# A change to a kernel

A Trainium2 kernel in Tile. Each change is traced through the code before it is run; then its result is given, and at the end why.

## The inputs

From the reference program:

~~~python
D_MODEL = 1024
BATCH = 1
SEQ = 128
DEPTH = 2
DEC_BATCH = 1
DEC_SEQ = 1024
PAST_LEN = 256
F32 = jnp.float32
GRID_W = 64
N_HEADS = 8
N_KV = 2
HEAD_DIM = 64
Q_GROUP = N_HEADS // N_KV
ATT_WIDTH = N_HEADS * HEAD_DIM
KV_WIDTH = N_KV * HEAD_DIM
ROPE_AXIS_DIM = HEAD_DIM // 2
ROPE_THETA = 10000.0
Q_BLOCK = 128
SC_WIDTH = D_MODEL - ATT_WIDTH
CONV_WIDTH = 3
C_HEADS = 8
C_DK = D_MODEL // C_HEADS
C_DV = D_MODEL // C_HEADS
C_WIDTH = C_HEADS * C_DK
CHUNK = 32
D_FF = 2816
N_ATTN_LAYERS = (DEPTH + 1) // 2
N_REC_LAYERS = DEPTH // 2
EVEN_IN_WIDTH = ATT_WIDTH + 2 * KV_WIDTH + 3 * SC_WIDTH
EVEN_SPLITS = (ATT_WIDTH, ATT_WIDTH + KV_WIDTH, ATT_WIDTH + 2 * KV_WIDTH,
               ATT_WIDTH + 2 * KV_WIDTH + SC_WIDTH, ATT_WIDTH + 2 * KV_WIDTH + 2 * SC_WIDTH)
ALPHA = (2 * DEPTH) ** 0.25
BETA = (8 * DEPTH) ** -0.25
EPS = 1e-6
kernel_name = 'hybrid_diffusion_prefix_trunk_step'
_drawn_inputs = setup_inputs
def setup_inputs(seed: int = 0) -> dict:
    key = jax.random.key(seed)
    ks = jax.random.split(key, 25)
    def nrm(idx, shape, scale):
        return jax.random.normal(ks[idx], shape, F32) * scale
    d_in = D_MODEL ** -0.5
    return {
        'x_prompt': nrm(0, (BATCH, SEQ, D_MODEL), 1.0),
        'x_sample': nrm(1, (DEC_BATCH, DEC_SEQ, D_MODEL), 1.0),
        'cache_k': nrm(2, (DEC_BATCH, N_ATTN_LAYERS, PAST_LEN, N_KV, HEAD_DIM), 1.0),
        'cache_v': nrm(3, (DEC_BATCH, N_ATTN_LAYERS, PAST_LEN, N_KV, HEAD_DIM), 1.0),
        'state_hgrn': nrm(4, (DEC_BATCH, N_REC_LAYERS, 2, C_HEADS, C_DK, C_DV), 0.5),
        'c': nrm(5, (DEC_BATCH, D_MODEL), 1.0),
        'c_ctx': nrm(6, (D_MODEL,), 1.0),
        'w_mod': nrm(7, (DEPTH, D_MODEL, 6 * D_MODEL), 0.5 * d_in),
        'b_mod': nrm(8, (DEPTH, 6 * D_MODEL), 0.02),
        'ln1_g': 1.0 + nrm(9, (DEPTH, D_MODEL), 0.02),
        'ln1_b': nrm(10, (DEPTH, D_MODEL), 0.02),
        'ln2_g': 1.0 + nrm(11, (DEPTH, D_MODEL), 0.02),
        'ln2_b': nrm(12, (DEPTH, D_MODEL), 0.02),
        'attn_w_in': nrm(13, (N_ATTN_LAYERS, D_MODEL, EVEN_IN_WIDTH), d_in),
        'attn_q_gain': 1.0 + nrm(14, (N_ATTN_LAYERS, HEAD_DIM), 0.02),
        'attn_k_gain': 1.0 + nrm(15, (N_ATTN_LAYERS, HEAD_DIM), 0.02),
        'sconv_w': nrm(16, (N_ATTN_LAYERS, CONV_WIDTH, SC_WIDTH), CONV_WIDTH ** -0.5),
        'attn_w_out': nrm(17, (N_ATTN_LAYERS, ATT_WIDTH + SC_WIDTH, D_MODEL), (ATT_WIDTH + SC_WIDTH) ** -0.5 * BETA),
        'hgrn_w_in': nrm(18, (N_REC_LAYERS, D_MODEL, 5 * C_WIDTH), d_in),
        'hgrn_lb_logits': nrm(19, (DEPTH, 2, C_WIDTH), 0.5),
        'hgrn_norm_g': 1.0 + nrm(20, (N_REC_LAYERS, C_DV), 0.02),
        'hgrn_w_out': nrm(21, (N_REC_LAYERS, C_WIDTH, D_MODEL), C_WIDTH ** -0.5 * BETA),
        'ffn_w_up': nrm(22, (DEPTH, D_MODEL, 2 * D_FF), d_in),
        'ffn_conv_w': nrm(23, (DEPTH, CONV_WIDTH, 2 * D_FF), CONV_WIDTH ** -0.5),
        'ffn_w_down': nrm(24, (DEPTH, D_FF, D_MODEL), D_FF ** -0.5 * BETA),
    }
def setup_inputs(seed=0):
    import zlib
    import numpy as np
    out = dict(_drawn_inputs(seed))
    spreads = {}
    factors = {'cache_k': 8.0,
     'cache_v': 8.0,
     'state_hgrn': 8.0,
     'attn_q_gain': 8.0,
     'attn_k_gain': 9.023,
     'hgrn_norm_g': 48.764}
    for name, (base, spread) in spreads.items():
        noise = np.random.default_rng([zlib.crc32(name.encode()), seed]).standard_normal(out[name].shape)
        drawn = base * np.exp(spread * noise) if base else spread * noise
        out[name] = jnp.asarray(drawn.astype(out[name].dtype))
    for name, factor in factors.items():
        out[name] = (out[name] * factor).astype(out[name].dtype)
    return out
~~~

## The kernel

This version passes the check below. Parts that the changes do not touch are left out, as marked.

~~~python
from contextlib import ExitStack
import numpy as np
import concourse.bass as bass
import concourse.tile as tile
from concourse import mybir
from concourse.masks import make_identity
F32 = mybir.dt.float32
F32R = mybir.dt.float32r
U8 = mybir.dt.uint8
I32 = mybir.dt.int32
AF = mybir.ActivationFunctionType
ALU = mybir.AluOpType
# ... lines 13 to 17 left out
D = 1024
KT = 8
NT = 9
NTOK = 1152
FF = 2816
NF = 22
# ... lines 24 to 28 left out
PW = 1160
# ... lines 30 to 39 left out
FGROUPS = [[0, 1], [2, 3, 4, 5], [6, 7, 8, 9], [10, 11, 12, 13], [14, 15, 16, 17], [18, 19, 20, 21]]
# ... lines 41 to 46 left out
FILL = {"arrays": 2, "level": 4, "state": 2, "out": 4}
# ... lines 48 to 55 left out
def build(tc, ins, outs, consts):
# ... lines 57 to 61 left out
    hp = ctx.enter_context(tc.tile_pool(name="hp", reuse_waits="tile", bufs=1))
    dp = ctx.enter_context(tc.tile_pool(name="dp", bufs=1, space=bass.MemoryType.DRAM))
# ... lines 64 to 195 left out
    def ln_stats(z, small, two=False):
        st = small.tile([P, 2, 6], F32, tag="bst", bufs=3, name="bst")
        mv = small.tile([P, 4], F32, tag="bmv", bufs=3, name="bmv")
        for hf in range(2):
            nc.vector.bn_stats(st[:, hf, :], z[:, hf * 512:(hf + 1) * 512])
# ... lines 201 to 381 left out
    mod_todo = [(0, f0) for f0 in range(2048, 6144, 512)] + [(1, 0)]
# ... lines 383 to 502 left out
    with ExitStack() as st:
# ... lines 504 to 507 left out
        for j in range(4):
# ... lines 509 to 513 left out
            mod_chunk(*mod_todo.pop(0), pd, "d")
# ... lines 515 to 522 left out
            if j < 3:
                mod_chunk(*mod_todo.pop(0), pd, "d")
# ... lines 525 to 531 left out
    with ExitStack() as st:
# ... lines 533 to 543 left out
        steps = pieces
# ... lines 545 to 627 left out
        def flip(i):
            g, kt = steps[i]
# ... lines 630 to 649 left out
        def values(i, now):
            g, kt = steps[i]
# ... lines 652 to 693 left out
        with tc.manual_schedule(engines={ET.PE, ET.Activation}):
            after = None
            PVL = 4
            total = len(steps)
# ... lines 698 to 729 left out
    xd = [dp.tile([NTOK, D], F32, name=f"xd{n}") for n in range(2)]
# ... lines 731 to 743 left out
    def out_projection():
# ... lines 745 to 750 left out
        def w_unit(n):
            hf, kk = n // 4, n % 4
            return wload(w_out[2 * kk * P:2 * (kk + 1) * P, hf * 512:(hf + 1) * 512]
# ... lines 754 to 772 left out
        def products(t, hf):
            o = oidx(t)
            if hf == 0:
                pss[t] = pd.tile([P, 2, 512], F32, tag="d", name="psd")
            for k in range(KT):
                w = units[4 * hf + k // 2]
                mm3(pss[t][:, hf, :], (rhsA[0].k(k, o, P), rhsA[1].k(k, o, P)),
# ... lines 780 to 782 left out
        for t in range(NT - 1, -1, -1):
# ... lines 784 to 788 left out
            for hf in range(t > 5, 2):
                products(t, hf)
# ... lines 791 to 813 left out
    def down_unit(l, u):
        w_dn = ins["ffn_w_down"][l].rearrange("(f p) d -> p f d", p=P)
        f0, hf = (0, u) if u < 2 else (2 + 4 * ((u - 2) // 4) + 2 * (u % 2), (u - 2) // 2 % 2)
        return w_dn[:, f0:f0 + 2, hf * 512:(hf + 1) * 512], 2, 512
    sraws = []
    def ffn_up(l, hT, mod_list, steps, y):
# ... lines 820 to 880 left out
        P0, NP = N0 // 2, NF
        NO = 7 * (NP - P0)
        wts, S, pr = {}, {}, {}
        def pair_raws(p):
            if p < NP:
# ... lines 886 to 939 left out
        for n in range(N0):
            if n == 0:
                for c in (2, 1, 0):
                    todo = steps.get(c - 1, [])
# ... lines 944 to 957 left out
            if n:
                conv(n - 1)
            if n + 3 < N0 + 2:
                raws[n + 3] = wraw(*up_cols(l, n + 3))
            if n + 2 < N0:
                ws[n + 2] = wsplit(*raws.pop(n + 2))
            if n == 0:
                for t in range(NT - 1, -1, -1):
                    nc.sync.dma_start(rows_of(xd[l], t), y[t])
                ypool["st"].close()
            if n == 1:
                fgs.close()
                tps = ExitStack()
                tp = tps.enter_context(tc.tile_pool(name=f"tp{l}", reuse_waits="tile", bufs=1, side="right"))
                for m in (1, 2, 4):
                    ts[m] = [tp.tile([P, 4, HW], F32R, tag=f"T{m}{q}", name=f"T{m}{q}") for q in range(2)]
                ts[3] = [hT[q].halves[0][:, :, HW:2 * HW] for q in range(2)]
                held = tp.tile([P, 4, HW], F32, tag="u", bufs=2, name="held")
            if 1 <= n <= 4:
                sums(n - 1)
        conv_sums(N0 - 1)
        for j in range(4):
            put(3, j, held[:, j, :], nc.gpsimd if j == 1 else nc.vector)
        conv_end(N0 - 1)
        first.close()
        pq = fs.enter_context(tc.tile_pool(name=f"pq{l}", reuse_waits="tile", bufs=4, space=PSUM))
        nc.sync.dma_start(sd[l][P0 - 1], cvs.pop(N0 - 1))
        old = None
        mod = mod_steps(mod_list, fp, lambda: pq.tile([P, 2, 512], F32, tag="q", name="psq")[:, 0, :])
        for p in range(P0, NP):
            last = p == NP - 1
            u = tp.tile([P, 4, HW], F32, tag="u", bufs=2, name="u")
            us = [u[:, 2 * x:2 * x + 2, :] for x in range(2)]
            e1 = fp.tile([P, HW], F32, tag="e1", name="e1")
            for q in range(7):
                o = 7 * (p - P0) + q
                operand(o + 4)
                if last and q == 2:
                    for x in range(2):
                        raws[x] = wraw(*down_unit(l, x))
                if last and q == 2:
                    for f in range(2):
                        raw = tp.tile([P, 4, HW], F32, tag=f"T2{f}", name="sraw").rearrange(
                            "p a b -> p (a b)")[:, :2 * HO]
                        nc.sync.dma_start(raw, sd[l][f][:, :2 * HO])
                        sraws.append(raw)
                if last and q == 4:
                    dws[0] = wsplit(*raws.pop(0))
                if last and q > 4:
                    split_s(l, q - 5, None)
                ps = pq.tile([P, 2, 512], F32, tag="q", name="psq")
                if old and q == 0:
                    old["t2"] = conv_first(p - 1, 1, old["us"][1])
                    conv_rest(p - 1, 1, old["us"][1], old["t2"])
                    old["t1"] = conv_first(p - 1, 0, old["us"][0])
                if old and q == 1:
                    nc.scalar.activation(old["t2"], old["t2"], AF.Silu)
                    conv_rest(p - 1, 0, old["us"][0], old["t1"])
                if old and q == 2:
                    nc.vector.tensor_tensor(old["t1"], old["t1"], old["t2"], op=ALU.mult)
                if old and q == 3:
                    keep(p - 1, old["t1"])
                    if p == P0 + 12:
                        gate_store(l, 5)
                product(o, ps)
                add = nc.vector.tensor_tensor
                b, e = ps[:, :, :HW // 2], two(e1)
                c11, c12, c21, c22 = (two(u[:, x, :]) for x in range(4))
                if q == 0:
                    nc.scalar.activation(e, b, AF.Copy)
                elif q == 1:
                    add(c12, e, b, op=ALU.add)
                elif q == 2:
                    add(c21, c12, b, op=ALU.add)
                elif q == 3:
                    add(c22, c21, b, op=ALU.add)
                    add(c12, c12, b, op=ALU.add)
                elif q == 4:
                    add(c11, e, b, op=ALU.add)
                elif q == 5:
# ... lines 1038 to 1044 stand in the diff
        t2 = conv_first(NP - 1, 1, us[1])
        conv_rest(NP - 1, 1, us[1], t2)
        t1 = conv_first(NP - 1, 0, us[0])
        nc.scalar.activation(t2, t2, AF.Silu)
        conv_rest(NP - 1, 0, us[0], t1)
        dws[1] = wsplit(*raws.pop(1))
        nc.vector.tensor_tensor(t1, t1, t2, op=ALU.mult)
        keep(NP - 1, t1)
        tps.close()
        fs.close()
        open_y(2 + l)
    def sraw(l, f, pool):
        raw = pool.tile([P, 2 * HO], F32, tag="sraw", bufs=2, name="sraw")
        nc.sync.dma_start(raw, sd[l][f][:, :2 * HO])
        return raw
    dws, parts = {}, {}
    def split_s(l, f, dw):
        gi = next(i for i, grp in enumerate(FGROUPS) if f in grp)
        n, a = f - FGROUPS[gi][0], gi % 2
        if n == 0:
            parts[gi] = [Halves([hp.tile([P, 4, PW], F32R, tag=f"h{q}{a}", name=f"s{q}{a}")]) for q in range(2)]
        raw = sraws.pop(0)
        hi, lo = (p.k(n, 0, 2 * HO) for p in parts[gi])
        nc.scalar.activation(hi, raw, AF.Copy)
        nc.vector.tensor_tensor(lo, raw, r32(hi), op=ALU.subtract)
        if dw and f + 2 < NF:
            sraws.append(sraw(l, f + 2, dw))
    def ffn_down(l, xsrc, mod_list, dw, tail, pre):
        with ExitStack() as st:
            lp = st.enter_context(tc.tile_pool(name=f"lp{l}", reuse_waits="tile", bufs=1))
            pl = st.enter_context(tc.tile_pool(name=f"plF{l}", reuse_waits="tile", bufs=2, space=PSUM))
            su = st.enter_context(ExitStack())
            pd = su.enter_context(tc.tile_pool(name=f"pdD{l}", reuse_waits="tile", bufs=6, space=PSUM))
            y = new_y()
            NU = NF
            us, raws = dws, {}
            def split_unit(u):
                us[u] = wsplit(*raws.pop(u), (lp, 3) if u in (5, 6, 7, 8, 12, 13, 14, 18, 19, 20) else None)
            def raw_unit(u):
                if u < NU:
                    raws[u] = wraw(*down_unit(l, u))
            def lbank():
                return pl.tile([P, 512], F32, tag="l", name="psl")
            def x1_tile():
                return lp.tile([P, D], F32, tag="xx", bufs=2, name="x1")
            rows = lp.tile([P, 2, D], F32, name="rows")
            def products(ps, gi, t, units):
                o = oidx(t)
                s, m = parts[gi], len(FGROUPS[gi])
                for n in range(m):
                    w = us[units[n // 2]]
                    mm3(ps, (s[0].k(n, o, P), s[1].k(n, o, P)), (w[0][:, n % 2, :], w[1][:, n % 2, :]),
                        n == 0, n == m - 1)
            later, xxs, gb = [], {}, None
            def x1_pair(n):
                if n < 18:
                    xx = x1_tile()
                    for a in range(2):
                        hf, t = (n + a) // 9, NT - 1 - (n + a) % 9
                        xxs[n + a] = xx[:, a * 512:(a + 1) * 512]
                        nc.sync.dma_start(xxs[n + a], rows_of(xsum, t)[:, hf * 512:(hf + 1) * 512])
            nf = 2
            raw_unit(2)
            raw_unit(3)
            while len(sraws) < 2:
                sraws.append(sraw(l, 2 + len(sraws), dw))
            gb = affine_rows(lp, l, 0)
            nc.scalar.activation(gb, gb, AF.Copy, scale=ALPHA)
            xsum = xh[1]
            def residual_of(t, gb):
                x = x1_tile()
                nc.sync.dma_start(x, rows_of(xsrc, t))
                yield
                yield
                for a, op in enumerate((ALU.mult, ALU.add)):
                    nc.gpsimd.tensor_tensor(x, x, gb[:, a, :], op=op)
                    yield
                yield
                nc.sync.dma_start(rows_of(xsum, t), x)
                yield
            stream = [s for t in range(NT - 1, -1, -1) for s in (residual_of(t, gb),) * 6]
            mod = mod_steps(mod_list, lp, lbank)
            for gi, grp in enumerate(FGROUPS[:-1]):
                for hf in range(2):
                    cols = slice(hf * 512, (hf + 1) * 512)
                    units = [hf] if gi == 0 else [4 * gi - 2 + 2 * hf, 4 * gi - 1 + 2 * hf]
                    nxt = [2, 3] if units == [1] else [] if gi == 0 else [units[0] + 2, units[0] + 3]
                    last = gi == len(FGROUPS) - 2
                    if last and hf:
                        nxt += [units[0] + 4]
                    for t in range(NT - 1, -1, -1):
                        ps = pd.tile([P, 512], F32, tag="d", name="psd")
                        products(ps, gi, t, units)
                        if gi == 0:
                            nc.scalar.activation(y[t][:, cols], ps, AF.Copy)
                        else:
                            nc.vector.tensor_tensor(y[t][:, cols], y[t][:, cols], ps, op=ALU.add)
                        if t in (8, 6, 3) and nxt:
                            u = nxt.pop(0)
                            split_unit(u)
                            raw_unit(u + 2)
                        if t in (7, 5, 4, 2) and nf < FGROUPS[gi + 1][-1] + 1 and (t > 3 or gi == 0):
                            if gi == 0 or nf < FGROUPS[gi + 1][0] + 2 * (hf + 1):
                                split_s(l, nf, dw)
                                nf += 1
                        if gi == 1 and t == 1 and hf == 0:
                            gate_load(l, 5, rows)
                        if gi == len(FGROUPS) - 3 and t == 1 and hf:
# ... lines 1153 to 1159 stand in the diff
                        if last:
                            yy = y[t][:, cols]
                            n = 9 * hf + NT - 1 - t
                            if n % 2 == 0:
                                x1_pair(n + 2)
                            nc.gpsimd.tensor_tensor(yy, yy, rows[:, cond_of(t), cols], op=ALU.mult)
                            later.append((yy, xxs.pop(n)))
                            if len(later) > 2:
                                a, b = later.pop(0)
                                nc.vector.tensor_tensor(a, a, b, op=ALU.add)
            for a, b in later:
                nc.vector.tensor_tensor(a, a, b, op=ALU.add)
            assert next(mod, None) is None
            su.close()
            pw = st.enter_context(tc.tile_pool(name=f"pwF{l}", reuse_waits="tile", bufs=3, space=PSUM))
            gi = len(FGROUPS) - 1
            todo, behind, end = [], [], None
            def settle(t):
                nonlocal behind
                if end:
                    end()
                for f in behind:
                    f()
                behind = tail(t, y, gb, x1_tile, lbank, lp, todo)
            for t in range(NT - 1, -1, -1):
                ps = pw.tile([P, 2, 512], F32, tag="w", name="psw")
                products(ps[:, 0, :], gi, t, [NU - 4, NU - 3])
                if t == NT - 1:
                    split_unit(NU - 1)
                else:
                    settle(t + 1)
                if todo:
                    todo.pop(0)()
                products(ps[:, 1, :], gi, t, [NU - 2, NU - 1])
                if todo:
                    todo.pop(0)()
                p2 = ps.rearrange("p a b -> p (a b)")
                nc.vector.tensor_tensor(p2, p2, rows[:, cond_of(t), :], op=ALU.mult)
                end = ln_sums(y[t], p2, lp)
                if t in pre:
                    pre[t]()
            settle(0)
            for f in behind:
                f()
            return y
    w0, later0 = [], []
    def tail0(t, y, gb, x1_tile, bank, lp, todo):
        if t == NT - 1:
            ln_scales(0, 1)
            state["h"] = tuple(Halves([hp.tile([P, 4, PW], F32R, tag=f"h{q}0", name=f"h{q}0"),
                                       parts[len(FGROUPS) - 1][q].halves[0]]) for q in range(2))
        if t % 3 == 0:
            c = t // 3
            fs = [lambda bank, tmp, k0=k0: ln_out(c, y[3 * c:3 * c + 3], 0, 1, bank, tmp, state["h"], hsegs(c, False),
                                                  (k0,)) for k0 in range(0, KT, 2)]
            if c == 2:
                state["tmp"] = lp.tile([P, 2, D], F32, tag="gb", name="hts"), 0
            def tmp():
                ts, n = state["tmp"]
                state["tmp"] = ts, 1 - n
                return ts[:, n, :768]
            n = (0, 3, 4)[c]
            later0.extend(fs[n:])
            now = [lambda f=f: f(bank, tmp) for f in fs[:n]]
            if c:
                todo.append(lambda: None)
            now[2:2] = [lambda: None] * (c == 2)
            todo += now
        return []
    state = {}
    region = ExitStack()
    region.enter_context(tc.manual_schedule(engines=ALL))
    open_y(0)
    y = new_y()
    prj = ExitStack()
# ... lines 1235 to 1241 stand in the diff
    def first_raw(n):
        w0.append(wraw(wcols(w_in, (0, 1024, 3072)[n]), KT, P))
    def first_split(n):
# ... lines 1245 to 1251 stand in the diff
    gpx, gsx, psx = ExitStack(), ExitStack(), ExitStack()
    gp = gpx.enter_context(tc.tile_pool(name="gp", reuse_waits="tile", bufs=1))
    gs = gsx.enter_context(tc.tile_pool(name="gs", reuse_waits="tile", bufs=1))
    pm = psx.enter_context(tc.tile_pool(name="pmG", reuse_waits="tile", bufs=2, space=PSUM))
    pp = psx.enter_context(tc.tile_pool(name="ppG", reuse_waits="tile", bufs=2, space=PSUM))
    psc = psx.enter_context(tc.tile_pool(name="pscG", reuse_waits="tile", bufs=4, space=PSUM))
    masks = gs.tile([P, 7, P], U8, name="masks")
    m32 = gp.tile([P, 4, NTOK], I32, tag="X", name="m32").rearrange("p a b -> p (a b)")[:, :7 * P].rearrange(
        "p (a b) -> p a b", b=P)
    nc.sync.dma_start(m32, consts["masks"])
    ng = colB[:, 108:109]
    w_out = ins["hgrn_w_out"][0]
    shared = {}
    def persistent(name, shape):
        if name not in shared:
            shared[name] = gp.tile(shape, F32, tag=name, name=name)
        return shared[name]
    def chunk_steps(w, evac, c):
        ps = pp.tile([P, 512], F32, tag="p", name="psp")
        a = c * 384
        for k in range(KT):
            mm3(ps[:, :384], (w[0][:, k, :], w[1][:, k, :]),
                (hT[0].k(k, a, 384), hT[1].k(k, a, 384)), k == 0, k == KT - 1)
            if k == KT - 1:
                evac(c, ps[:, :384])
            yield True
    def pmt():
        return pm.tile([P, 512], F32, tag="m", name="psm")
    def pst():
        return psc.tile([P, 512], F32, tag="s", name="pss")
    def wtile(name):
        return gp.tile([P, 384], F32, tag="w", bufs=8, name=name)
    KBF, QAB, QAF, KBB = range(4)
    def scan_ap(X, a0, a1, c0, n, h):
        base = X[:, a0, c0:c0 + n]
        return bass.AP(base.tensor, base.offset,
                       [list(base.ap[0]), [2 * h, n // (2 * h)], [(a1 - a0) * NTOK + h, 2], [1, h]])
    def colsof(c):
        return slice(c * 384, (c + 1) * 384)
    def t3(ap):
        return ap.rearrange("p (a b) -> p a b", b=P)
    class Head:
        def __init__(self, h):
            self.h = h
            self.q = {}
            self.kk = {}
            self.km = {}
            self.done = set()
        def ev_f(self, dr):
            def ev(c, ps):
                if not hasattr(self, "fb"):
                    self.fb = gs.tile([P, 2, NTOK], F32, tag="fb", name="fb")
                col = dr * KT + self.h
                f = self.fb[:, dr, colsof(c)]
                nc.scalar.activation(f, ps, AF.Sigmoid)
                nc.scalar.activation(f, f, AF.Identity, bias=lbc[:, 0, col:col + 1], scale=lbc[:, 1, col:col + 1])
            return ev
        def ev_q(self, c, ps):
            self.q[c] = gp.tile([P, 384], F32, tag="q", bufs=3, name="q")
            nc.scalar.activation(self.q[c], ps, AF.Copy)
        def ev_i(self, c, ps):
            V = persistent("V", [P, NT, P])
            iT = wtile("iT")
            nc.scalar.activation(iT, ps, AF.Copy)
            def later():
                assert self.h == 0 or c in heads[self.h - 1].done
                pt = pmt()
                for q3 in range(3):
                    nc.tensor.transpose(pt[:, q3 * P:(q3 + 1) * P], iT[:, q3 * P:(q3 + 1) * P], ident)
                nc.scalar.activation(V[:, 3 * c:3 * c + 3, :].rearrange("p a b -> p (a b)"), pt[:, :384], AF.Copy)
            soon.append(later)
        def ev_g(self, c, ps):
            sg = persistent("sg", [P, NTOK])
            nc.scalar.activation(sg[:, colsof(c)], ps, AF.Silu)
            if self.h == 7:
                og_load(c)
        def begin(self):
            self.X = persistent("X", [P, 4, NTOK])
            self.sT = persistent("sT", [P, NT, P])
            self.T128 = gp.tile([P, 2, NT], F32, tag="T128", bufs=2, name="T128")
# ... lines 1332 to 1448 left out
    def og_load(c, a=0, n=EARLY):
        nc.sync.dma_start(r32(hT[1].ks(a, n, c * 384, 384)), ogd[a:a + n, :, colsof(c)].rearrange("h p n -> p h n"))
        if a == 0:
            late.append((at["steps"] + 8, lambda: og_split(c, a, n, nc.vector)))
# ... lines 1453 to 1481 left out
    at = {"steps": 0}
# ... lines 1483 to 1487 left out
    def projections():
# ... lines 1489 to 1503 left out
        late.append((at["steps"] + 2, rest))
        yield from early()
    def early():
        for t in range(NT - 1, -1, -1):
            pss = [pp.tile([P, 512], F32, tag="p", name="pse") for _ in range(2)]
            for h in range(EARLY):
                w = flat(wts[NS + h])
                for hf, ps in enumerate(pss):
                    cols = slice(hf * 512, (hf + 1) * 512)
# ... lines 1513 to 1520 left out
    def fill(n):
        for _ in range(n):
            for job in [job for job in late if job[0] <= at["steps"]]:
                late.remove(job)
                job[1]()
            at["steps"] += 1
            next(todo, None)
    def upto(e):
        fill(max(0, end_of(e) - at["steps"]))
# ... lines 1530 to 1578 left out
    mod = mod_steps(mod_todo[7:11], rp, pst)
# ... lines 1580 to 1595 left out
    for h in range(8):
# ... lines 1597 to 1600 left out
        steps = end_of(pq(h + 1)) - 6 * FILL["state"] if nh else end_of(pg(7))
        steps -= at["steps"]
        items = [(lv, c) for lv in range(7) for c in (2, 1, 0)]
        hd.mixed_keys(*items[0])
        for n, e in enumerate(items):
# ... lines 1606 to 1610 left out
            fill(steps * (n + 1) // 21 - steps * n // 21)
# ... lines 1612 to 1697 left out
    def recurrence_out():
# ... lines 1699 to 1713 left out
        for t in range(NT - 1, -1, -1):
# ... lines 1715 to 1719 left out
            for hf in range(2):
                cols = slice(hf * 512, (hf + 1) * 512)
                for h in range(EARLY, 8):
                    w = units[h]
                    mm3(ps[:, hf, :], (hT[0].k(h, t * P, P), hT[1].k(h, t * P, P)), (w[0][:, cols], w[1][:, cols]),
                        h == EARLY, h == 7)
                if hf == 0 and end:
# ... lines 1727 to 1731 left out
                if hf and todo and t < 2:
# ... lines 1733 to 1745 left out
    steps = {0: recurrence_out()}
# ... lines 1747 to 1753 left out
    ffn_up(1, hT, mod_todo[11:], steps, y)
    dwx = ExitStack()
    dw = dwx.enter_context(tc.tile_pool(name="dw1", reuse_waits="tile", bufs=1))
    ffn_down(1, xd[1], [], dw, tail1, {})
# ... lines 1758 to 1802 left out
~~~

## The check

Each version is built for the chip and then run in the instruction-level simulator with its race detector on. The run must end, and the outputs must be finite and agree with the reference within bounds. A version can fail by a data race, a semaphore race, a deadlock, NaN or inf, wrong values, a read of memory that it has not written, or a refusal by the build. The simulator fills memory that was never written with NaN and refuses most reads of bytes that still belong to an earlier tile. Tile gives a tile its slot at its first write; tiles of one tag take their slots in the order in which the code first writes them, while other ready work may be reordered; a deadlock over slots is found when the kernel is built. The race detector takes semaphore waits and drains, with what follows from them, as order. Queue order serves between TensorE's matmuls and transposes, except in the row-tile case below; on another engine it does not order a compute instruction's write after an earlier compute instruction's read, whatever the distance. It also counts as data races, when nothing orders them, two engines on one PSUM bank and 32-partition quadrant, reads included; two matmuls from different row tiles of one tiling mode into one bank and quadrant; and two Pool instructions in which different Q7 cores both read or both write the same 16 partitions, the cores being counted from each operand's start partition. A wait on an engine's compute instruction covers its earlier compute instructions. Most reads of SBUF or PSUM bytes last written under another tensor's name are refused, padding included.

## Change 1, to the kernel above

~~~diff
--- before.py
+++ after.py
@@ -1038,7 +1038,7 @@
                     add(c21, c21, b, op=ALU.add)
                 elif q == 6:
                     add(c12, c12, b, op=ALU.add)
-                if o % 3 == 1 and p < NP - 1:
+                if o % 4 == 1 and p < NP - 1:
                     next(mod, None)
             old = {"us": us}
         assert next(mod, None) is None
@@ -1153,7 +1153,7 @@
                             x1_pair(0)
                         if gi and stream:
                             next(stream.pop(0))
-                        if gi and (t + hf) % 2:
+                        if gi and ((t + hf) % 2 or t == 0):
                             next(mod, None)
                         if last and l and t == 8 and hf == 0:
                             gb = affine_rows(lp, l, 1)
@@ -1235,7 +1235,7 @@
     steps = {0: out_projection()}
     prj.close()
     mod_todo += [(1, f0) for f0 in range(512, 6144, 512)]
-    ffn_up(0, rhsA, mod_todo[:4], steps, y)
+    ffn_up(0, rhsA, mod_todo[:3], steps, y)
     dwx = ExitStack()
     dw = dwx.enter_context(tc.tile_pool(name="dw0", reuse_waits="tile", bufs=1))
     w_in = ins["hgrn_w_in"][0]
@@ -1245,7 +1245,7 @@
         w0[n] = wsplit(*w0[n], eng=nc.vector)
         if n == 0:
             first_raw(2)
-    y = ffn_down(0, xd[0], mod_todo[4:7], dw, tail0, {7: lambda: (first_raw(0), first_raw(1)), 4: lambda: first_split(0),
+    y = ffn_down(0, xd[0], mod_todo[3:7], dw, tail0, {7: lambda: (first_raw(0), first_raw(1)), 4: lambda: first_split(0),
                                        2: lambda: first_split(1), 0: lambda: first_split(2)})
     dwx.close()
     hT = state["h"]
~~~

### Trace

1. The hunks, in order.
 - Hunk 1, `ffn_up`: `o % 3 == 1` becomes `o % 4 == 1`. The generator `mod` is advanced less often, in both layers. It touches the banks of `pq` tag "q" and the tiles it takes from `fp`.
 - Hunk 2, `ffn_down`: `or t == 0` adds advances of `mod`. It touches `pl` tag "l" and `lp`.
 - Hunk 3: layer 0's `ffn_up` gets `mod_todo[:3]` instead of `[:4]`.
 - Hunk 4: layer 0's `ffn_down` gets `mod_todo[3:7]` instead of `[4:7]`.

2. Is every chunk still computed once? The list starts with 8 entries (0,2048) to (0,5632) plus (1,0), which is 9. The printed pops take 4 at each `j` and 3 under `j < 3`, so 7 are gone. Left are (0,5632) and (1,0); 11 entries from (1,512) to (1,5632) follow. The slices are now [:3], [3:7], [7:11] and [11:], covering 13 entries without gap or overlap. Only index 3, (1,1024), moves. Coverage closes.

3. Are there enough advances in `ffn_up`? `assert next(mod, None) is None` demands exhaustion. The value of N0 is left out. `sums(n - 1)` for n = 1 to 4 and the pairing `N0 // 2` suggest N0 = 6 and P0 = 3. Then p runs 3 to 20 before the last pair, so o is 0 to 125. The old test fires at 1, 4, ..., 124, 42 times for four chunks. The new one fires at 1, 5, ..., 125, 32 times for three. Both allow 10 yields a chunk. With P0 = 4, o ends at 118: 40 old calls and 30 new, again 10 a chunk. The body of `mod_steps` is left out, so the yield count itself is not visible. The old bound of about 10 a chunk carries over if the cost is proportional to chunks.

4. Are there enough advances in `ffn_down`? gi = 1 to 4 run with nine t and two hf. Before, hf = 0 fired at t = 7, 5, 3, 1 and hf = 1 at t = 8, 6, 4, 2, 0: 9 a group, 36 in all for three chunks. Now hf = 0 also fires at t = 0, and hf = 1 had t = 0 already: 10 a group, 40 in all for four chunks. That again admits 10 yields a chunk, matching step 3's bound. For layer 1 the list is empty and `next(mod, None)` returns None at once.

5. Does layer 0's gate still exist when stored? `gate_store(l, 5)` runs at p = P0 + 12, q = 3, which is o = 87. Gate 5 is columns 5120 to 6143; (0,5120) was popped early and (0,5632) is index 0, the first chunk. Advances before o = 87 are at 1 to 85, 22 of them. One chunk of at most about 10 yields is complete.

6. Does layer 1's gate exist? Its list is `mod_todo[11:]`, which is (1,5120) and (1,5632), both feeding gate 5, and both must be written before o = 87. Before, 1 to 85 in steps of 3 gave 29 advances; now there are 22. Two chunks at 10 yields need 20, and a closing piece after the last yield runs on advance 21, at o = 81. That leaves one advance. This is the tightest place; by this count a fixed start-up cost inside the generator beyond one step would break it, but no printed line shows one.

7. Is (1,1024) needed before its new place finishes? Layer 1's first shift and scale lie in columns 0 to 2047. The printed candidate reader is `ln_scales(0, 1)` in `tail0`, at t = 8. It runs after `assert next(mod, None) is None` and `su.close()`. Index 4, (1,1536), already came from this same stretch, so its neighbour may too. No earlier reader is printed.

8. Can the added advance create a slot cycle or a bank conflict? At the hf boundary the advances now fall at t = 1, t = 0 and then t = 8. `lbank` takes from `pl` with two banks; `pd` holds six, eight together, and these are distinct tiles. Under Tile, reuse of a bank waits for its readers. The generator's tiles come in its own order, fewer steps apart. Whether `mod_steps` shares a raw tag with `wraw` is left out; if it does, `split_unit(u)` and `raw_unit(u + 2)` would interleave differently. No printed line closes a cycle.

9. Do sizes or operands change? None: the chunk shape, pools and engines are the same, with a longer generator in `lp` and a shorter one in `fp`. The generator's matmuls write tiles of their own, so no accumulation group is split by another's bank.

10. Weighing. The step budgets rebalance to 10 a chunk in both places, and the moved chunk is finished before its reader. The riskiest access is layer 1's `gate_store(l, 5)` read of (1,5632), closed by 22 advances at o = 1 to 85 against about 20 or 21 needed. The forecast is a pass, with the unseen yield count as the remaining risk.

Verdict before the run: it passes the check (chance of passing: 80 in 100).

### Result

The version passed the check. It also gave the right result on a Trainium2 chip.

## Why change 1 passed

A near version read memory that it had not written, or went out of bounds:

~~~text
RuntimeError: Attempt to read data for sbuf tensor mods_79 (id: 13) accessed memory that's partially uninitialized
~~~

From that version to this one:

~~~diff
--- before.py
+++ after.py
@@ -1246,5 +1246,5 @@
         if n == 0:
             first_raw(2)
-    y = ffn_down(0, xd[0], mod_todo[4:7], dw, tail0, {7: lambda: (first_raw(0), first_raw(1)), 4: lambda: first_split(0),
+    y = ffn_down(0, xd[0], mod_todo[3:7], dw, tail0, {7: lambda: (first_raw(0), first_raw(1)), 4: lambda: first_split(0),
                                        2: lambda: first_split(1), 0: lambda: first_split(2)})
     dwx.close()
~~~

The easiest break was the hand-over of chunks between the two feed-forward phases of layer 0. `ffn_up(0, rhsA, mod_todo[:3], steps, y)` stops before index 3, so something else has to compute that chunk. By the printed pops, index 3 is (1, 1024). `mod_todo[3:7]` in the call of `ffn_down` takes it up, and with `[7:11]` and `[11:]` the four slices cover all 13 entries once.

The near version differs only in that call: it kept `mod_todo[4:7]`. Index 3 then fell in no slice, 512 columns of modulation values were never written, and the simulator stopped with `sbuf tensor mods_79` "partially uninitialized". The message does not name the columns or the reader; that they are those of index 3 is likely, as no other line differs.

The rule comes from the code and the message: consecutive slices of a work list must meet, because each omitted entry is memory never written. `assert next(mod, None) is None` cannot catch this, since it tests only that the given slice was used up. The pass also shows that the assert held with the new rates: 40 advances for four chunks in `ffn_down` against 36 for three before.

The trace in hindsight. Step 2 decided it: the slices cover "13 entries without gap or overlap", which recounts as 2 left after seven printed pops plus 11 appended. Its counts of 36 and 40 in step 4, and 29 and 22 advances before o = 87 in steps 5 and 6, also recount. Step 3 guesses N0, and its 10 yields a chunk, used again in steps 4 to 6, rest on the left-out body of `mod_steps`. Step 7's reader is inferred, and step 8 leaves the raw tag open. The pass settles for the simulator that the generators were used up, the gate of layer 1 was written in time and no slot cycle arose; the correct chip run agrees on the values.

To carry over. When the boundary of a sliced work list moves in one call, check that the next call starts at the same index, and that the advances there still use up the longer slice; an exhaustion assert does not see an entry that no slice holds.
